# A change to a kernel

A Trainium2 kernel in raw Bass for eight cores. Each change is traced through the code before it is run; then its result is given, and at the end why.

## The inputs

From the reference program:

~~~python
D_MODEL = 1024
BATCH = 8
SEQ = 2048
DEPTH = 1
HEAD_DIM = 64
N_HEADS_A = 8
N_KV_A = 2
N_HEADS_B = 8
N_KV_B = 2
WIDTH_A = N_HEADS_A * HEAD_DIM
WIDTH_B = N_HEADS_B * HEAD_DIM
MIX_WIDTH = WIDTH_A + WIDTH_B
KV_A = N_KV_A * HEAD_DIM
KV_B = N_KV_B * HEAD_DIM
SPLIT_SIZES = (WIDTH_A, KV_A, KV_A, WIDTH_A, WIDTH_B, KV_B, KV_B, WIDTH_B)
IN_COLS = sum(SPLIT_SIZES)
Q_BLOCK = 128
WINDOW = 128
GRID_W = 64
ROPE_THETA = 10000.0
N_BUCKETS = 32
MAX_DISTANCE = 128
EPS = 1e-6
MASK_VALUE = -1e30
def setup_inputs(seed: int = 0) -> dict:
    key = jax.random.key(seed)
    ks = jax.random.split(key, 14)
    f32 = jnp.float32
    x = jax.random.normal(ks[0], (BATCH, SEQ, D_MODEL), f32)
    c = jax.random.normal(ks[1], (BATCH, D_MODEL), f32)
    w_ada = jax.random.normal(ks[2], (DEPTH, D_MODEL, 3 * D_MODEL), f32) * (0.3 * D_MODEL ** -0.5)
    b_ada = jax.random.normal(ks[3], (DEPTH, 3 * D_MODEL), f32) * 0.01
    g_pre = 1.0 + 0.05 * jax.random.normal(ks[4], (DEPTH, D_MODEL), f32)
    g_post = 1.0 + 0.05 * jax.random.normal(ks[5], (DEPTH, D_MODEL), f32)
    w_in = jax.random.normal(ks[6], (DEPTH, D_MODEL, IN_COLS), f32) * D_MODEL ** -0.5
    qn_a = 1.0 + 0.05 * jax.random.normal(ks[7], (DEPTH, HEAD_DIM), f32)
    kn_a = 1.0 + 0.05 * jax.random.normal(ks[8], (DEPTH, HEAD_DIM), f32)
    sink_b = jax.random.normal(ks[9], (DEPTH, N_HEADS_B), f32)
    w_out = jax.random.normal(ks[10], (DEPTH, MIX_WIDTH, D_MODEL), f32) * MIX_WIDTH ** -0.5
    rel_table = jax.random.normal(ks[11], (N_BUCKETS, N_HEADS_B), f32) * 0.5
    return {"x": x, "c": c, "w_ada": w_ada, "b_ada": b_ada, "g_pre": g_pre,
            "g_post": g_post, "w_in": w_in, "qn_a": qn_a, "kn_a": kn_a,
            "sink_b": sink_b, "w_out": w_out, "rel_table": rel_table}
~~~

## The kernel

This version passes the check below. Parts that the changes do not touch are left out, as marked.

~~~python
import contextlib
import numpy as np
import concourse.bass as bass
import concourse.mybir as mybir
from concourse.bass_utils import run_bass_kernel_spmd
F32 = mybir.dt.float32
BF16 = mybir.dt.bfloat16
AF = mybir.ActivationFunctionType
ALU = mybir.AluOpType
AX = mybir.AxisListType
S = 2048
D = 1024
NT = 16
KC = 8
# ... lines 15 to 46 left out
def build_program():
    nc = bass.Bass("TRN2", target_bir_lowering=False)
    def din(name, shape):
        return nc.dram_tensor(name, list(shape), F32, kind="ExternalInput").ap()
# ... lines 51 to 74 left out
    with contextlib.ExitStack() as stack:
        TOTAL_WORDS = 52880
        big = stack.enter_context(nc.sbuf_tensor("big", [128, TOTAL_WORDS], F32))
        psum = stack.enter_context(nc.psum_tensor("psum", [128, 8, 512], F32))
        def sem(name):
            return stack.enter_context(nc.semaphore(name))
# ... lines 81 to 92 left out
        o_X = region(1024)
# ... lines 94 to 99 left out
        def f32v(o, n, parts=slice(0, 128)):
            return big[parts, o:o + n]
        def bf16v(o, nwords, parts=slice(0, 128)):
            return big[parts, o:o + nwords].bitcast(BF16)
        hT = bf16v(o_hT, 8192).rearrange("p (k t) -> p k t", k=8)
        GT = bf16v(o_G, 8192).rearrange("p (k t) -> p k t", k=8)
        QKA = bf16v(o_QKA, 5120).rearrange("p (k t) -> p k t", k=5)
        QB = bf16v(o_QB, 4096).rearrange("p (k t) -> p k t", k=4)
        KB = bf16v(o_KB, 1024)
        V = bf16v(o_V, 2048).rearrange("p (b d) -> p b d", b=16)
        BT = f32v(o_BT, 3072).rearrange("p (h j) -> p h j", h=8)
        GG = f32v(o_GG, 1024)
        Wqkv = bf16v(o_W, 3584).rearrange("p (k n) -> p k n", k=8)
        wslot = [bf16v(o_W + i * 512, 512).rearrange("p (k n) -> p k n", k=8) for i in range(12)]
        woslot = [bf16v(o_W + i * 512, 512) for i in range(12)]
        wgate = bf16v(o_W + 7 * 512, 2048).rearrange("p (k n) -> p k n", k=8)
        grow = big[0:1, o_W + 1024:o_W + 2048]
        SLOT_KB, SLOT_QB, SLOT_GB = 7, (8, 9, 10, 11), (0, 1, 2, 3)
        SLOT_GA = (4, 5, 6, 4)
        SLOT_WO = (0, 1, 5, 6, 2, 3, 7, 8)
# ... lines 120 to 130 left out
        cact_bf = bf16v(small(4), 4)
# ... lines 132 to 141 left out
        sinkb = f32v(small(8), 8)
        nsink = f32v(small(8), 8)
        nm = f32v(small(128), 128)
        den = f32v(small(128), 128)
        es = f32v(small(128), 128)
        ones_f = f32v(small(128), 128)
# ... lines 148 to 162 left out
        oh = big[0:32, o_BT + 8:o_BT + 520]
        frow = big[0:8, o_BT + 520:o_BT + 1032]
        madd = big[0:8, o_BT + 1032:o_BT + 1544]
        PT = [bf16v(o_A + i * 512, 512).rearrange("p (u q) -> p u q", u=2) for i in range(4)]
# ... lines 167 to 172 stand in the diff
        ytile = [f32v(o_QKA + i * 1024, 1024) for i in range(3)]
        xr = [f32v(o_QB + i * 1024, 1024) for i in range(3)]
        junk5 = PT[0]
        def bank(b, parts=slice(0, 128)):
            return psum[parts, b, :]
        def bank_bf(b):
            return psum[:, b, :].bitcast(BF16)
        lo, hi = slice(0, 64), slice(64, 128)
        d_c, d_bada, d_gpre, d_gains, d_rope = sem("d_c"), sem("d_bada"), sem("d_gpre"), sem("d_gains"), sem("d_rope")
        d_rel, d_oh, d_madd, d_sink, d_cbf = sem("d_rel"), sem("d_oh"), sem("d_madd"), sem("d_sink"), sem("d_cbf")
        d_scr, d_bt, d_bgate, d_gpost = sem("d_scr"), sem("d_bt"), sem("d_bgate"), sem("d_gpost")
        d_wada = [sem(f"d_wada{i}") for i in range(4)]
        d_wgate = sem("d_wgate")
        d_xt = [sem(f"d_xt{i}") for i in range(NXT)]
        d_wqk, d_wv = sem("d_wqk"), sem("d_wv")
        d_slot = [sem(f"d_slot{i}") for i in range(12)]
        d_wo = [sem(f"d_wo{i}") for i in range(8)]
        d_shuf = [sem(f"d_shuf{i}") for i in range(12)]
        d_ptb = [sem(f"d_ptb{i}") for i in range(2)]
        d_xr = [sem(f"d_xr{i}") for i in range(3)]
        d_out = [sem(f"d_out{i}") for i in range(3)]
        s_init, s_cexp, s_cact, s_mod, s_a1 = sem("s_init"), sem("s_cexp"), sem("s_cact"), sem("s_mod"), sem("s_a1")
        s_sq1, s_ln1, s_rstd, s_xn, s_T, s_hT = sem("s_sq1"), sem("s_ln1"), sem("s_rstd"), sem("s_xn"), sem("s_T"), sem("s_hT")
        s_rtab, s_brow, s_frow, s_nsink = sem("s_rtab"), sem("s_brow"), sem("s_frow"), sem("s_nsink")
        s_rmm, s_rsq, s_rss, s_rln, s_rrq = sem("s_rmm"), sem("s_rsq"), sem("s_rss"), sem("s_rln"), sem("s_rrq")
# ... lines 198 to 204 stand in the diff
        s_bp0 = sem("s_bp0")
        s_y, s_ysq, s_yln, s_yrstd, s_yt, s_yadd = sem("s_y"), sem("s_ysq"), sem("s_yln"), sem("s_yrstd"), sem("s_yt"), sem("s_yadd")
        def rope_banks(r):
# ... lines 208 to 259 stand in the diff
            e.dma_start(out=c_sb, in_=cT_d).then_inc(d_c, 16)
            e.dma_start(out=badaT, in_=badaT_d).then_inc(d_bada, 16)
            e.dma_start(out=gpreT, in_=gpreT_d).then_inc(d_gpre, 16)
# ... lines 263 to 269 left out
            e.dma_start(out=sinkb, in_=bass.AP(sink_d.tensor, 0, [[0, 128], [1, 8]])).then_inc(d_sink, 16)
# ... lines 271 to 273 left out
            for nt in range(4):
                for tb in range(NXT + 4 * nt, min(NXT + 4 * nt + 4, NT)):
# ... lines 276 to 282 left out
                if nt == 2:
                    e.wait_ge(d_scr, 16)
                    e.dma_start(out=BT, in_=bass.AP(scr_t, 127, [[511, 128], [65536, 8], [1, 384]])).then_inc(d_bt, 16)
            e.dma_start(out=GG[0:1, :], in_=gpost_d).then_inc(d_gpost, 16)
            for n in range(NT):
                for hb in range(2):
                    e.wait_ge(s_bn, 2 * n + hb + 1)
                    if n == 0:
                        e.wait_ge(s_bp0, hb + 1)
# ... lines 292 to 299 stand in the diff
            for tb in range(NT):
                e.wait_ge(s_yadd, tb + 1)
                e.dma_start(out=out_v[tb], in_=ytile[tb % 3]).then_inc(d_out[tb % 3], 16)
                if tb + 3 < NT:
                    e.dma_start(out=xr[tb % 3], in_=x_v[tb + 3]).then_inc(d_xr[tb % 3], 16)
            for i in range(3):
                e.wait_ge(d_out[i], 16 * len(range(i, NT, 3)))
        def sp_shuffle(e, r, nt):
            tsl = slice(nt * 512, (nt + 1) * 512)
            st = stage[r % 2]
            e.wait_ge(s_rst, r + 1)
            for q in range(4):
                if r % 3 == 0:
                    d0 = 64 * (q % 2) + 32 * (q // 2)
                    e.dma_start(out=QKA[d0:d0 + 32, 4, tsl], in_=st[32 * q:32 * q + 32, 0, :]).then_inc(d_shuf[r], 16)
                else:
                    for s in range(2):
                        d0 = 64 * (q // 2) + 32 * s
                        e.dma_start(out=QKA[d0:d0 + 32, 2 * (r % 3 - 1) + q % 2, tsl], in_=st[32 * q:32 * q + 32, s, :]).then_inc(d_shuf[r], 16)
        def pool_program(e):
# ... lines 320 to 324 left out
            for i in range(5):
                e.dma_start(out=wslot[7 + i], in_=win_v[:, :, 896 + i * 128:1024 + i * 128]).then_inc(d_slot[7 + i], 16)
# ... lines 327 to 334 left out
            for i in range(4):
                e.dma_start(out=wslot[SLOT_GB[i]], in_=win_v[:, :, 2048 + i * 128:2176 + i * 128]).then_inc(d_slot[SLOT_GB[i]], 16)
                if i < 3:
                    e.dma_start(out=wslot[SLOT_GA[i]], in_=win_v[:, :, 1536 + i * 128:1664 + i * 128]).then_inc(d_slot[SLOT_GA[i]], 16)
            for n in range(NT):
# ... lines 340 to 353 stand in the diff
                    e.wait_ge(s_g2, 2)
                    for ch in range(4, 8):
                        e.dma_start(out=woslot[SLOT_WO[ch]], in_=wout_v[:, ch, :]).then_inc(d_wo[ch], 16)
        def pool_rope(e, r):
# ... lines 358 to 361 left out
            if r % 3 == 0:
                e.tensor_tensor(out=a[lo, 0, :], in0=a[lo, 0, :], in1=b[lo, 0, :], op=ALU.subtract).then_inc(s_radd, 1)
                e.wait_ge(s_radd, 2 * r + 1)
                e.tensor_tensor(out=a[hi, 0, :], in0=a[hi, 0, :], in1=b[hi, 0, :], op=ALU.add).then_inc(s_radd, 1)
            else:
                e.tensor_tensor(out=a[:, 0, :], in0=a[:, 0, :], in1=b[:, 0, :], op=ALU.subtract).then_inc(s_radd, 1)
                e.tensor_tensor(out=a[:, 1, :], in0=a[:, 1, :], in1=b[:, 1, :], op=ALU.add).then_inc(s_radd, 1)
        def pool_b_norm(e, n, hb):
            c0, c1 = keys(n)
            jsl = slice(128 * c0, 128 * c1)
            i0 = 8 * n + 4 * hb
            e.wait_ge(s_br, 2 * n + hb + 1)
            if n == 0:
                e.memset(P4[hb][:, :, 0:128], 0.0).then_inc(s_bp0, 1)
            if n >= 1:
                e.wait_ge(d_ptb[hb], 16 * n)
            e.tensor_tensor(out=P4[hb][:, :, jsl], in0=s4[hb][:, :, jsl], in1=den[:, i0:i0 + 4].unsqueeze(2).broadcast_to([128, 4, 128 * (c1 - c0)]),
                            op=ALU.mult).then_inc(s_bn, 1)
        def pe_program(e):
# ... lines 381 to 386 left out
            for cb in range(4):
                e.wait_ge(d_wada[cb], 16)
                for j in range(4):
                    fc = cb * 4 + j
                    for kc in range(KC):
                        mm = e.matmul(bank(7)[:, fc:fc + 1], wab[cb][:, kc, j * 128:(j + 1) * 128], cact_bf[:, kc:kc + 1],
                                      start=(kc == 0), stop=(kc == KC - 1))
                mm.then_inc(s_mod, 1)
            pe_transpose(e, 0, (2, 3))
            e.wait_ge(s_frow, 1)
            for nt in range(4):
# ... lines 398 to 409 left out
                else:
                    pe_pre(e, 0)
                    pe_rope_sum(e, r + 2)
                    for i in range(1, len(pre_jobs)):
# ... lines 414 to 438 stand in the diff
                if 4 * nt + f >= 2:
                    e.wait_ge(s_hT, 2 * (4 * nt + f - 1))
                for i in range(4):
                    e.wait_ge(s_xn, 4 * nt + i + 1)
                    for k in range(2):
                        kc = 2 * f + k
                        mm = e.transpose(tps[:, k, i * 128:(i + 1) * 128], xn[i][:, kc * 128:(kc + 1) * 128], ident_bf)
                mm.then_inc(s_T, 1)
        def pe_rope_proj(e, r, nt):
            ba, bb = rope_banks(r)
            tsl = slice(nt * 512, (nt + 1) * 512)
# ... lines 450 to 458 left out
            else:
                c0 = 128 + 256 * (r % 3 - 1)
                cols = ((ba, c0), (bb, c0 + 128))
            for b, c0 in cols:
                for kc in range(KC):
                    mm = e.matmul(bank(b), Wqkv[:, kc, c0:c0 + 128], hT[:, kc, tsl], start=(kc == 0), stop=(kc == KC - 1))
# ... lines 465 to 474 left out
        def pe_v(e, i):
# ... lines 476 to 478 left out
            if i >= 1:
                e.wait_ge(s_vev, i)
            for half in range(2):
                tb = 2 * i + half
                for kc in range(KC):
                    mm = e.matmul(bank(7)[:, half * 256:(half + 1) * 256], hT[:, kc, tb * 128:(tb + 1) * 128], Wqkv[:, kc, 640:896],
                                  start=(kc == 0), stop=(kc == KC - 1))
            mm.then_inc(s_v, 1)
        def pe_pre(e, i):
            k, j, nt = pre_jobs[i]
            slot = SLOT_KB if k == "kb" else SLOT_QB[j]
            if nt == 0:
                e.wait_ge(d_slot[slot], 16)
            if i < 2:
                e.wait_ge(s_hT, 32)
            if i >= 2:
                e.wait_ge(s_pfe, i - 1)
            for kc in range(KC):
                mm = e.matmul(bank(i % 2), wslot[slot][:, kc, :], hT[:, kc, nt * 512:(nt + 1) * 512], start=(kc == 0), stop=(kc == KC - 1))
            mm.then_inc(s_pf, 1)
        def pe_a_qk(e, i):
            hp, qc, kb = itersA[i]
            sL, sU = a_banks(i)
            if hp == 0 and qc == 0 and kb % 4 == 0:
                e.wait_ge(d_shuf[3 * (kb // 4)], 64)
# ... lines 504 to 510 stand in the diff
            if i >= 2:
                e.wait_ge(s_exp, i - 1)
            qsl, ksl = slice(qc * 512, (qc + 1) * 512), slice(kb * 128, (kb + 1) * 128)
            e.matmul(bank(sL), QKA[lo, 4, ksl], QKA[lo, hp, qsl], start=True, stop=True)
            e.matmul(bank(sU), QKA[hi, 4, ksl], QKA[hi, hp, qsl], start=True, stop=True).then_inc(s_qk, 1)
        def pe_a_pv(e, i):
            hp, qc, kb = itersA[i]
            g = i // NT
            pt = PT[i % 4]
            st, sp_ = (kb == 0), (kb == NT - 1)
            if i == 0:
                e.wait_ge(s_rt, n_rt(12))
                e.wait_ge(s_vev, 8)
            if kb == 0 and g >= 1:
                e.wait_ge(s_apc, 2 * g)
            e.wait_ge(s_exp, i + 1)
            e.matmul(bank(OB1, lo), V[:, kb, 0:64], pt[:, 0, :], start=st, stop=sp_)
# ... lines 528 to 614 stand in the diff
                e.wait_ge(s_yt, tb - 1)
            for n in range(2):
                for ch in range(8):
                    mm = e.matmul(bank(b0 + n), GT[:, ch, tb * 128:(tb + 1) * 128], woslot[SLOT_WO[ch]][:, n * 512:(n + 1) * 512],
                                  start=(ch == 0), stop=(ch == 7))
            mm.then_inc(s_y, 1)
        def act_program(e):
            e.wait_ge(d_c, 16)
            e.activation(out=e_sb, in_=c_sb, func=AF.Exp, scale=-1.0).then_inc(s_cexp, 1)
            e.wait_ge(s_init, 6)
            act_x(e, 0)
            for nt in range(4):
# ... lines 627 to 633 left out
                act_rope_sq(e, r + 2)
                act_rope_rq(e, r + 1)
                act_v(e, 2 * nt + 1)
# ... lines 637 to 653 stand in the diff
                e.wait_ge(s_y, tb + 1)
                e.activation(out=junk5, in_=yps, func=AF.Square, accum_out=ss5[:, tb:tb + 1]).then_inc(s_ysq, 1)
                e.wait_ge(s_ysq, tb + 1)
                e.activation(out=rstd5[:, tb:tb + 1], in_=ss5[:, tb:tb + 1], func=AF.Ln, scale=1.0 / D, bias=4 * EPS).then_inc(s_yln, 1)
                e.wait_ge(s_yln, tb + 1)
                e.activation(out=rstd5[:, tb:tb + 1], in_=rstd5[:, tb:tb + 1], func=AF.Exp, scale=-0.5).then_inc(s_yrstd, 1)
        def act_x(e, nt):
            for tb in range(4 * nt, 4 * nt + 4):
# ... lines 662 to 664 left out
                e.activation(out=junk, in_=xt[tb % NXT], func=AF.Square, accum_out=ss1[:, tb:tb + 1]).then_inc(s_sq1, 1)
            bsl = slice(4 * nt, 4 * nt + 4)
            e.wait_ge(s_sq1, 4 * nt + 4)
            e.activation(out=rstd1[:, bsl], in_=ss1[:, bsl], func=AF.Ln, scale=1.0 / D, bias=EPS).then_inc(s_ln1, 1)
            e.wait_ge(s_ln1, nt + 1)
            e.activation(out=rstd1[:, bsl], in_=rstd1[:, bsl], func=AF.Exp, scale=-0.5).then_inc(s_rstd, 1)
# ... lines 671 to 679 left out
        def act_rope_rq(e, r):
# ... lines 681 to 683 left out
            e.activation(out=rq[r % 2], in_=bank(6), func=AF.Ln, scale=1.0 / 64, bias=EPS).then_inc(s_rln, 1)
            e.wait_ge(s_rln, r + 1)
            e.activation(out=rq[r % 2], in_=rq[r % 2], func=AF.Exp, scale=-0.5).then_inc(s_rrq, 1)
        def act_v(e, i):
            e.wait_ge(s_v, i + 1)
            e.activation(out=V[:, 2 * i:2 * i + 2, :], in_=bank(7).rearrange("p (b d) -> p b d", b=2), func=AF.Copy).then_inc(s_vev, 1)
        def act_pre(e, i):
            k, j, nt = pre_jobs[i]
            tsl = slice(nt * 512, (nt + 1) * 512)
            e.wait_ge(s_pf, i + 1)
            if i == 0:
                e.wait_ge(s_xn, NT)
            e.activation(out=KB[:, tsl] if k == "kb" else QB[:, j, tsl], in_=bank(i % 2), func=AF.Copy).then_inc(s_pfe, 1)
        def act_a_exp(e, i):
            sL, sU = a_banks(i)
            e.wait_ge(s_qk, i + 1)
            if i == 0:
                e.wait_ge(s_rt, n_rt(12))
            if i >= 4:
# ... lines 703 to 725 stand in the diff
            e.memset(ones_f, 1.0).then_inc(s_init, 1)
            e.memset(ss1, 0.0).then_inc(s_init, 1)
            e.memset(ss5, 0.0).then_inc(s_init, 1)
            e.memset(den, 0.0).then_inc(s_init, 1)
            e.memset(nm, 0.0).then_inc(s_init, 1)
            e.wait_ge(s_cexp, 1)
            e.tensor_scalar(out=e_sb, in0=e_sb, scalar1=1.0, scalar2=1.0, op0=ALU.add, op1=ALU.mult).then_inc(s_cact, 1)
# ... lines 733 to 737 left out
            e.tensor_copy(out=cact_bf, in_=cact_f).then_inc(s_cact, 1)
            dve_xn(e, 0)
            e.wait_ge(d_sink, 16)
            e.tensor_scalar(out=nsink, in0=sinkb, scalar1=-1.0, scalar2=1.0, op0=ALU.mult, op1=ALU.mult).then_inc(s_nsink, 1)
            e.wait_ge(s_brow, 1)
            e.wait_ge(d_madd, 16)
            e.scalar_tensor_tensor(out=frow, in0=bank(6, slice(0, 8)), scalar=8.0, in1=madd, op0=ALU.mult, op1=ALU.add).then_inc(s_frow, 1)
# ... lines 745 to 747 left out
            e.tensor_tensor(out=modT, in0=bank(7)[:, 0:16], in1=badaT[:, 0:16], op=ALU.add).then_inc(s_a1, 1)
            e.wait_ge(s_a1, 1)
            e.scalar_tensor_tensor(out=a1, in0=modT[:, 8:16], scalar=1.0, in1=gpreT, op0=ALU.add, op1=ALU.mult).then_inc(s_a1, 1)
# ... lines 751 to 764 left out
                dve_rope_out(e, r + 2)
            e.wait_ge(s_rst, 12)
            e.wait_ge(d_shuf[10], 128)
# ... lines 768 to 799 stand in the diff
                e.wait_ge(s_yrstd, tb + 1)
                if tb >= 3:
                    e.wait_ge(d_out[yi], 16 * (tb // 3))
                e.scalar_tensor_tensor(out=ytile[yi].rearrange("p (u q) -> p u q", u=2), in0=psum[:, b0:b0 + 2, :], scalar=rstd5[:, tb:tb + 1],
                                       in1=GG.rearrange("p (u q) -> p u q", u=2), op0=ALU.mult, op1=ALU.mult).then_inc(s_yt, 1)
# ... lines 805 to 810 stand in the diff
                e.wait_ge(s_T, 4 * nt)
            for i in range(4):
                tb = 4 * nt + i
                e.tensor_scalar_mul(out=xn[i], in0=xt[tb % NXT], scalar1=rstd1[:, tb:tb + 1]).then_inc(s_xn, 1)
        def dve_hT(e, nt):
            for kc in range(KC):
                if kc % 2 == 0:
                    e.wait_ge(s_T, 4 * nt + kc // 2 + 1)
                src = bank_bf((kc // 2) % 2).rearrange("p (k t) -> p k t", k=2)
                e.tensor_scalar(out=hT[:, kc, nt * 512:(nt + 1) * 512], in0=src[:, kc % 2, :], scalar1=a1[:, kc:kc + 1], scalar2=modT[:, kc:kc + 1],
                                op0=ALU.mult, op1=ALU.add).then_inc(s_hT, 1)
        def dve_rope_t(e, r, nt):
            ba, bb = rope_banks(r)
            tsl = slice(nt * 512, (nt + 1) * 512)
# ... lines 825 to 830 left out
            if r % 3 == 0:
                g = gains[:, 2:3]
                e.scalar_tensor_tensor(out=a[:, 0, :], in0=bank(ba), scalar=g, in1=cosT[:, tsl], op0=ALU.mult, op1=ALU.mult).then_inc(s_rt, 1)
                e.scalar_tensor_tensor(out=b[lo, 0, :], in0=bank(ba, hi), scalar=g[hi], in1=sinT[hi, tsl], op0=ALU.mult, op1=ALU.mult).then_inc(s_rt, 1)
                e.scalar_tensor_tensor(out=b[hi, 0, :], in0=bank(ba, lo), scalar=g[lo], in1=sinT[lo, tsl], op0=ALU.mult, op1=ALU.mult).then_inc(s_rt, 1)
            else:
# ... lines 837 to 839 left out
                e.scalar_tensor_tensor(out=a[:, 1, :], in0=bank(bb), scalar=gs, in1=cosT[:, tsl], op0=ALU.mult, op1=ALU.mult).then_inc(s_rt, 1)
                e.scalar_tensor_tensor(out=b[:, 1, :], in0=bank(ba), scalar=gf, in1=sinT[:, tsl], op0=ALU.mult, op1=ALU.mult).then_inc(s_rt, 1)
# ... lines 842 to 850 left out
        def dve_a_copy(e, g):
            e.wait_ge(s_pv, NT * (g + 1))
            if g >= 1:
                e.wait_ge(s_ap, 6 * g)
            e.tensor_copy(out=Rs, in_=bank(OB2)).then_inc(s_apc, 1)
            e.tensor_copy(out=Os, in_=bank(OB1)).then_inc(s_apc, 1)
        def dve_a_recip(e, g, k):
            qsl = slice(128 * k, 128 * k + 128)
            if k == 0:
                e.wait_ge(s_apc, 2 * g + 2)
            e.reciprocal(out=Rs[:, qsl], in_=Rs[:, qsl]).then_inc(s_ap, 1)
        def dve_a_post(e, g):
# ... lines 863 to 909 stand in the diff
            e.wait_ge(s_bex, 4 * k + 4)
            e.wait_ge(s_bes, k + 1)
            e.tensor_tensor(out=den[:, i0:i0 + 4], in0=den[:, i0:i0 + 4], in1=es[:, i0:i0 + 4], op=ALU.add).then_inc(s_bden, 1)
            e.wait_ge(s_bden, k + 1)
            e.reciprocal(out=den[:, i0:i0 + 4], in_=den[:, i0:i0 + 4]).then_inc(s_br, 1)
        def dve_b_out(e, n):
# ... lines 916 to 923 stand in the diff
            def _(e):
                sp_program(e)
            @block.gpsimd
            def _(e):
                pool_program(e)
            @block.tensor
            def _(e):
                pe_program(e)
            @block.scalar
            def _(e):
                act_program(e)
            @block.vector
            def _(e):
# ... lines 937 to 939 left out
def _host_inputs(x, c, w_ada, b_ada, g_pre, g_post, w_in, qn_a, kn_a, sink_b, w_out, rel_table):
# ... lines 941 to 955 left out
    qa, ka, va, ga = w_in[:, 0:512], w_in[:, 512:640], w_in[:, 640:768], w_in[:, 768:1280]
    qb, kb, vb, gb = w_in[:, 1280:1792], w_in[:, 1792:1920], w_in[:, 1920:2048], w_in[:, 2048:2560]
# ... lines 958 to 1002 left out
~~~

## The check

Each version is built for the chip and then run in the instruction-level simulator with its race detector on. The run must end, and the outputs must be finite and agree with the reference within bounds. A version can fail by a data race, a semaphore race, a deadlock, NaN or inf, wrong values, a read of memory that it has not written, or a refusal by the build. The simulator fills memory that was never written with NaN and refuses most reads of bytes that still belong to an earlier tile. The race detector takes semaphore waits and drains, with what follows from them, as order. Queue order serves between TensorE's matmuls and transposes, except in the row-tile case below; on another engine it does not order a compute instruction's write after an earlier compute instruction's read, whatever the distance. It also counts as data races, when nothing orders them, two engines on one PSUM bank and 32-partition quadrant, reads included; two matmuls from different row tiles of one tiling mode into one bank and quadrant; and two Pool instructions in which different Q7 cores both read or both write the same 16 partitions, the cores being counted from each operand's start partition. A wait on an engine's compute instruction covers its earlier compute instructions. Most reads of SBUF or PSUM bytes last written under another tensor's name are refused, padding included.

## Change 1, to the kernel above

~~~diff
--- before.py
+++ after.py
@@ -167,6 +167,7 @@
         Os = f32v(o_A + 2048, 512)
         Rs = f32v(o_A + 2560, 512)
         etmp = [f32v(o_A + 3072 + i * 512, 512) for i in range(2)]
+        xg = [f32v(o_X + i * 512, 512) for i in range(2)]
         s4 = [f32v(o_B + i * 1536, 1536).rearrange("p (h j) -> p h j", h=4) for i in range(2)]
         P4 = [bf16v(o_B + 3072 + i * 768, 768).rearrange("p (h j) -> p h j", h=4) for i in range(2)]
         PTB = [bf16v(o_B + 4608 + i * 1536, 1536).rearrange("p (b q) -> p b q", b=24) for i in range(2)]
@@ -198,7 +199,7 @@
         s_rt, s_radd, s_rst = sem("s_rt"), sem("s_radd"), sem("s_rst")
         s_v, s_vev, s_pf, s_pfe = sem("s_v"), sem("s_vev"), sem("s_pf"), sem("s_pfe")
         s_qk, s_exp, s_pv, s_apc, s_ap = sem("s_qk"), sem("s_exp"), sem("s_pv"), sem("s_apc"), sem("s_ap")
-        s_f, s_kq, s_tanh, s_gt = sem("s_f"), sem("s_kq"), sem("s_tanh"), sem("s_gt")
+        s_f, s_fev, s_tanh, s_gt = sem("s_f"), sem("s_fev"), sem("s_tanh"), sem("s_gt")
         s_g1, s_gr, s_g2, s_gg = sem("s_g1"), sem("s_gr"), sem("s_g2"), sem("s_gg")
         s_bqk, s_ttr, s_bts, s_bex, s_bes = sem("s_bqk"), sem("s_ttr"), sem("s_bts"), sem("s_bex"), sem("s_bes")
         s_bden, s_br, s_bn, s_bpv, s_bo = sem("s_bden"), sem("s_br"), sem("s_bn"), sem("s_bpv"), sem("s_bo")
@@ -208,52 +209,48 @@
             return (2, 3) if r % 2 == 0 else (4, 5)
         def n_rt(r):
             return 11 * (r // 3) + (0, 3, 7)[r % 3]
-        pre_jobs = [("kb", 0, 0), ("qb", 0, 0), ("qb", 1, 0), ("qb", 2, 0), ("qb", 3, 0), ("kb", 0, 1)]
+        pre_jobs = [("kb", 0, 0), ("qb", 0, 0), ("qb", 1, 0), ("qb", 2, 0), ("qb", 3, 0), ("kb", 0, 1), ("kb", 0, 2), ("kb", 0, 3)]
+        NP = len(pre_jobs)
         itersA = [(hp, qc, kb) for hp in range(4) for qc in range(4) for kb in range(NT)]
         nA = len(itersA)
         def a_banks(i):
             return (0, 1) if i % 2 == 0 else (2, 3)
         OB1, OB2 = 4, 5
-        aux = [[] for _ in range(nA)]
+        nM = nA // 2
+        others = [("gb", 3, 0)]
+        for nt in range(1, 4):
+            others += [("qb", j, nt) for j in range(4)] + [("gb", j, nt) for j in range(4)]
+        work = [[] for _ in range(nM)]
+        feats = []
+        def place(m, job):
+            feats.append(job)
+            work[m].append(job + (0,))
+            work[m + 1].append(job + (1,))
         for G in range(16):
-            b = 16 * G
-            for j in range(4):
-                aux[b + 2 * j].append(("bqk", G, j))
-            if G >= 1:
-                aux[b + 3].append(("bpv", G - 1, 0))
-            aux[b + 8].append(("ga", G // 4, G % 4))
-        for j in range(4):
-            aux[(10, 11, 13, 14)[j]].append(("gb", j, 0))
-        for nt in range(1, 4):
-            todo = ([("kb", 0, nt + 1)] if nt < 3 else []) + [("qb", j, nt) for j in range(4)] + [("gb", j, nt) for j in range(4)]
-            for k, job in enumerate(todo):
-                aux[16 * (4 * nt - 3 + k // 3) + 10 + 2 * (k % 3)].append(job)
-        for n in range(2):
-            aux[16 * (12 + n) + 10].append(("g1", n, 0))
-            aux[16 * (12 + n) + 12].append(("g2", n, 0))
-        aux[nA - 1].append(("bpv", NT - 1, 0))
-        jobs = [(i, k, a, b) for i in range(nA) for k, a, b in aux[i]]
-        number = {}
-        count = {}
-        before = {}
-        bank_of = {}
-        last_in = {6: None, 7: None}
-        turn = 0
-        for i, k, a, b in jobs:
-            kind = "kq" if k in ("kb", "qb") else "g" if k in ("ga", "gb") else k
-            number[(k, a, b)] = count.get(kind, 0)
-            count[kind] = count.get(kind, 0) + 1
-            if k not in ("bqk", "bpv", "g1", "g2"):
-                number[("f", k, a, b)] = count.get("f", 0)
-                count["f"] = count.get("f", 0) + 1
-            if k == "bqk":
-                before[(k, a, b)] = (last_in[6], last_in[7])
-                last_in[6] = last_in[7] = (k, a, b)
-            else:
-                bank_of[(k, a, b)] = 6 + turn
-                before[(k, a, b)] = last_in[6 + turn]
-                last_in[6 + turn] = (k, a, b)
-                turn = 1 - turn
+            m0 = 8 * G
+            if G == 0:
+                place(m0, ("gb", 0, 0))
+                place(m0 + 2, ("gb", 1, 0))
+            else:
+                for k in range(2):
+                    if 2 * (G - 1) + k < len(others):
+                        place(m0 + 2 * k, others[2 * (G - 1) + k])
+            if G == 13:
+                work[m0 + 2].append(("g1", 0, 0, 0))
+                work[m0 + 3].append(("g2", 0, 0, 0))
+            if G == 14:
+                work[m0].append(("g1", 1, 0, 0))
+                work[m0 + 1].append(("g2", 1, 0, 0))
+            place(m0 + 4, ("ga", G // 4, G % 4))
+            if G == 0:
+                place(m0 + 6, ("gb", 2, 0))
+            else:
+                work[m0 + 7].append(("bpv", G - 1, 0, 0))
+        number = {job: k for k, job in enumerate(feats)}
+        gates = [job for job in feats if job[0] in ("ga", "gb")]
+        gate_number = {job: k for k, job in enumerate(gates)}
+        in_bank6 = [w[0:3] for ws in work for w in ws if w[3] == 0] + [("bpv", NT - 1, 0)]
+        order6 = {job: k for k, job in enumerate(in_bank6)}
         def keys(n):
             return (1 if n == 0 else 0), (2 if n == NT - 1 else 3)
         def sp_program(e):
@@ -292,8 +289,8 @@
                     if n >= 2:
                         e.wait_ge(s_bpv, n - 1)
                     e.dma_start_transpose(out=PTB[n % 2][:, 12 * hb:12 * hb + 12, :], in_=P4[hb].rearrange("p h j -> p (h j)")).then_inc(d_ptb[hb], 16)
-                if n == 11:
-                    e.wait_ge(s_gt, number[("gb", 3, 3)] + 1)
+                if n == 12:
+                    e.wait_ge(s_fev, number[("gb", 3, 3)] + 1)
                     e.dma_start(out=grow, in_=bgate_d).then_inc(d_bgate, 16)
             for tb in range(3):
                 e.dma_start(out=xr[tb], in_=x_v[tb]).then_inc(d_xr[tb], 16)
@@ -340,14 +337,15 @@
                 for hb in range(2):
                     pool_b_norm(e, n, hb)
                 if n == 4:
-                    e.wait_ge(s_f, number[("f", "ga", 0, 3)] + 1)
+                    e.wait_ge(s_f, number[("ga", 0, 3)] + 1)
                     e.dma_start(out=wslot[SLOT_GA[3]], in_=win_v[:, :, 1920:2048]).then_inc(d_slot[SLOT_GA[3]], 16)
                 if n == 11:
-                    e.wait_ge(s_f, number[("f", "gb", 3, 3)] + 1)
+                    e.wait_ge(s_f, number[("qb", 3, 3)] + 1)
                     e.dma_start(out=wgate, in_=wada_v[:, :, 2048:2560]).then_inc(d_wgate, 16)
+                if n == 12:
+                    e.wait_ge(s_f, number[("gb", 3, 3)] + 1)
                     for ch in range(4):
                         e.dma_start(out=woslot[SLOT_WO[ch]], in_=wout_v[:, ch, :]).then_inc(d_wo[ch], 16)
-                if n == 12:
                     e.wait_ge(s_g1, 1)
                     e.dma_start(out=wgate, in_=wada_v[:, :, 2560:3072]).then_inc(d_wgate, 16)
                 if n == 14:
@@ -414,25 +412,28 @@
                         pe_pre(e, i)
             pe_a_qk(e, 0)
             pe_a_qk(e, 1)
-            for i in range(nA):
-                if i + 2 < nA:
-                    pe_a_qk(e, i + 2)
-                pe_a_pv(e, i)
-                for k, a, b in aux[i]:
-                    if k == "bqk":
-                        pe_b_qk(e, a, b)
-                    elif k == "bpv":
+            for m in range(nM):
+                if m + 1 < nM:
+                    pe_a_qk(e, 2 * m + 2)
+                    pe_a_qk(e, 2 * m + 3)
+                pe_b_qk(e, m // 8, m % 8)
+                pe_a_pv(e, 2 * m)
+                pe_a_pv(e, 2 * m + 1)
+                for k, a, b, part in work[m]:
+                    if k == "bpv":
                         pe_b_pv(e, a)
                     elif k == "g1":
                         pe_gate(e, a)
                     elif k == "g2":
                         pe_gate_bcast(e, a)
                     else:
-                        pe_feat(e, k, a, b)
+                        pe_feat(e, k, a, b, part)
             for ch in range(8):
                 e.wait_ge(d_wo[ch], 16)
             for tb in range(NT):
                 pe_out(e, tb)
+                if tb == 3:
+                    pe_b_pv(e, NT - 1)
         def pe_transpose(e, nt, fills):
             for f in fills:
                 tps = bank_bf(f % 2).rearrange("p (k t) -> p k t", k=2)
@@ -504,7 +505,7 @@
             if hp % 2 == 0 and kb == 0:
                 e.wait_ge(d_shuf[3 * qc + 1 + hp // 2], 128)
             if i == 0:
-                e.wait_ge(s_pfe, 6)
+                e.wait_ge(s_pfe, NP)
             if i == 1:
                 e.wait_ge(s_rt, n_rt(11))
                 e.wait_ge(s_rsq, 11)
@@ -528,87 +529,75 @@
             e.matmul(bank(OB1, hi), V[:, kb, 64:128], pt[:, 1, :], start=st, stop=sp_)
             e.matmul(bank(OB2, lo), ones_bf, pt[:, 0, :], start=st, stop=sp_)
             e.matmul(bank(OB2, hi), ones_bf, pt[:, 1, :], start=st, stop=sp_).then_inc(s_pv, 1)
-        def pe_wait_aux_bank(e, job, b):
-            prev = before[job][b - 6] if job[0] == "bqk" else before[job]
-            if prev is None:
-                if b == 6:
-                    e.wait_ge(s_rln, 12)
-                else:
-                    e.wait_ge(s_vev, 8)
-            elif prev[0] == "bqk":
-                e.wait_ge(s_ttr, 2 * number[prev] + b - 5)
-            elif prev[0] == "bpv":
-                e.wait_ge(s_bo, number[prev] + 1)
-            elif prev[0] == "g1":
-                e.wait_ge(s_gr, 2 * number[prev] + 1)
-            elif prev[0] == "g2":
-                e.wait_ge(s_gg, number[prev] + 1)
-            elif prev[0] in ("kb", "qb"):
-                e.wait_ge(s_kq, number[prev] + 1)
-            else:
-                e.wait_ge(s_gt, number[prev] + 1)
-        def pe_feat(e, k, j, nt):
-            b = bank_of[(k, j, nt)]
-            if k == "kb":
-                slot = SLOT_KB
-            elif k == "qb":
+        def pe_wait_bank6(e, job):
+            k = order6[job]
+            if k == 0:
+                e.wait_ge(s_rln, 12)
+                return
+            kind, a, b = in_bank6[k - 1]
+            if kind == "bpv":
+                e.wait_ge(s_bo, a + 1)
+            elif kind == "g1":
+                e.wait_ge(s_gr, 2 * a + 1)
+            elif kind == "g2":
+                e.wait_ge(s_gg, a + 1)
+            else:
+                e.wait_ge(s_fev, number[(kind, a, b)] + 1)
+        def pe_feat(e, k, j, nt, part):
+            if k == "qb":
                 slot = SLOT_QB[j]
             elif k == "gb":
                 slot = SLOT_GB[j]
-                if nt == 0:
+                if nt == 0 and part == 0:
                     e.wait_ge(d_slot[slot], 16)
             else:
                 slot = SLOT_GA[j]
-                if nt == 0:
+                if nt == 0 and part == 0:
                     e.wait_ge(d_slot[slot], 32 if j == 3 else 16)
-            pe_wait_aux_bank(e, (k, j, nt), b)
+            if part == 0:
+                pe_wait_bank6(e, (k, j, nt))
+            for kc in range(4 * part, 4 * part + 4):
+                mm = e.matmul(bank(6), wslot[slot][:, kc, :], hT[:, kc, nt * 512:(nt + 1) * 512], start=(kc == 0), stop=(kc == KC - 1))
+            if part == 1:
+                mm.then_inc(s_f, 1)
+        def pe_gate(e, n):
+            e.wait_ge(d_wgate, 16 * (n + 1))
+            pe_wait_bank6(e, ("g1", n, 0))
             for kc in range(KC):
-                mm = e.matmul(bank(b), wslot[slot][:, kc, :], hT[:, kc, nt * 512:(nt + 1) * 512], start=(kc == 0), stop=(kc == KC - 1))
-            mm.then_inc(s_f, 1)
-        def pe_gate(e, n):
-            b = bank_of[("g1", n, 0)]
-            e.wait_ge(d_wgate, 16 * (n + 1))
-            pe_wait_aux_bank(e, ("g1", n, 0), b)
-            for kc in range(KC):
-                mm = e.matmul(bank(b, slice(0, 1)), cact_bf[:, kc:kc + 1], wgate[:, kc, :], start=(kc == 0), stop=(kc == KC - 1))
+                mm = e.matmul(bank(6, slice(0, 1)), cact_bf[:, kc:kc + 1], wgate[:, kc, :], start=(kc == 0), stop=(kc == KC - 1))
             mm.then_inc(s_g1, 1)
         def pe_gate_bcast(e, n):
-            b = bank_of[("g2", n, 0)]
-            pe_wait_aux_bank(e, ("g2", n, 0), b)
+            pe_wait_bank6(e, ("g2", n, 0))
             e.wait_ge(s_gr, 2 * n + 2)
-            e.matmul(bank(b), ones_f[0:1, :], grow[:, n * 512:(n + 1) * 512], start=True, stop=True).then_inc(s_g2, 1)
-        def pe_b_qk(e, n, j):
+            e.matmul(bank(6), ones_f[0:1, :], grow[:, n * 512:(n + 1) * 512], start=True, stop=True).then_inc(s_g2, 1)
+        def pe_b_qk(e, n, h):
+            j, parts = 2 * (h // 4) + h % 2, (lo, hi)[(h // 2) % 2]
             c0, c1 = keys(n)
-            w = 128 * (c1 - c0)
             ksl = slice(128 * (n - 1 + c0), 128 * (n - 1 + c1))
             qsl = slice(128 * n, 128 * (n + 1))
-            pe_wait_aux_bank(e, ("bqk", n, j), 6)
-            pe_wait_aux_bank(e, ("bqk", n, j), 7)
-            if j == 0:
-                if n == 0:
-                    e.wait_ge(s_pfe, 6)
-                if n % 4 == 0 and n >= 4:
-                    e.wait_ge(s_kq, number[("qb", 3, n // 4)] + 1)
-                if n in (7, 11):
-                    e.wait_ge(s_kq, number[("kb", 0, (n + 1) // 4)] + 1)
-            e.matmul(bank(6)[:, 0:w], QB[lo, j, qsl], KB[lo, ksl], start=True, stop=True)
-            e.matmul(bank(7)[:, 0:w], QB[hi, j, qsl], KB[hi, ksl], start=True, stop=True).then_inc(s_bqk, 1)
+            if n == 0 and h == 0:
+                e.wait_ge(s_pfe, NP)
+                e.wait_ge(s_vev, 8)
+            else:
+                e.wait_ge(s_ttr, 8 * n + h)
+            if h == 0 and n % 4 == 0 and n >= 4:
+                e.wait_ge(s_fev, number[("qb", 3, n // 4)] + 1)
+            e.matmul(bank(7)[:, 0:128 * (c1 - c0)], QB[parts, j, qsl], KB[parts, ksl], start=True, stop=True).then_inc(s_bqk, 1)
         def pe_b_pv(e, n):
-            b = bank_of[("bpv", n, 0)]
             c0, c1 = keys(n)
             pt = PTB[n % 2].rearrange("p (g u j c) q -> p g u j c q", g=2, u=2, j=2)
-            pe_wait_aux_bank(e, ("bpv", n, 0), b)
+            pe_wait_bank6(e, ("bpv", n, 0))
             for hb in range(2):
                 e.wait_ge(d_ptb[hb], 16 * (n + 1))
             for c in range(c0, c1):
                 for u, parts in ((0, lo), (1, hi)):
-                    mm = e.matmul(bank(b, parts), V[:, n - 1 + c, 128 + 64 * u:192 + 64 * u], pt[:, :, u, :, c, :], start=(c == c0), stop=(c == c1 - 1))
+                    mm = e.matmul(bank(6, parts), V[:, n - 1 + c, 128 + 64 * u:192 + 64 * u], pt[:, :, u, :, c, :], start=(c == c0), stop=(c == c1 - 1))
             mm.then_inc(s_bpv, 1)
         def pe_out(e, tb):
             b0 = 0 if tb % 2 == 0 else 2
             if tb % 4 == 0:
                 e.wait_ge(s_ap, 6 * (13 + tb // 4))
-                e.wait_ge(s_bo, min(tb + 4, NT))
+            e.wait_ge(s_bo, tb + 1)
             if tb < 2:
                 e.wait_ge(s_exp, nA - 1 + tb)
             if tb >= 2:
@@ -637,17 +626,15 @@
                 act_rope_rq(e, r + 2)
             for i in range(len(pre_jobs)):
                 act_pre(e, i)
-            for i in range(nA + 4):
-                if i < nA:
-                    act_a_exp(e, i)
-                if 2 <= i < nA + 2:
-                    for k, a, b in aux[i - 2]:
-                        if k in ("ga", "gb"):
+            for m in range(nM + 1):
+                if m < nM:
+                    act_a_exp(e, 2 * m)
+                    act_a_exp(e, 2 * m + 1)
+                if m >= 1:
+                    act_b_exp(e, (m - 1) // 8, (m - 1) % 8)
+                    for k, a, b, part in work[m - 1]:
+                        if k in ("ga", "gb") and part == 1:
                             act_tanh(e, k, a, b)
-                if 3 <= i < nA + 3:
-                    for k, a, b in aux[i - 3]:
-                        if k == "bqk":
-                            act_b_exp(e, a, b)
             for tb in range(NT):
                 b0 = 0 if tb % 2 == 0 else 2
                 yps = psum[:, b0:b0 + 2, :]
@@ -703,23 +690,20 @@
                 e.wait_ge(s_pv, i - 3)
             e.activation(out=PT[i % 4], in_=psum[:, sL:sL + 2, :], func=AF.Exp, scale=0.125).then_inc(s_exp, 1)
         def act_tanh(e, k, j, nt):
-            m = number[(k, j, nt)]
-            e.wait_ge(s_f, number[("f", k, j, nt)] + 1)
-            if m >= 2:
-                e.wait_ge(s_gt, m - 1)
-            e.activation(out=etmp[m % 2], in_=bank(bank_of[(k, j, nt)]), func=AF.Tanh, scale=0.5).then_inc(s_tanh, 1)
-        def act_b_exp(e, n, j):
-            hb, jj = j // 2, j % 2
+            g = gate_number[(k, j, nt)]
+            e.wait_ge(s_fev, number[(k, j, nt)] + 1)
+            if g >= 2:
+                e.wait_ge(s_gt, g - 1)
+            e.activation(out=etmp[g % 2], in_=xg[g % 2], func=AF.Tanh, scale=0.5).then_inc(s_tanh, 1)
+        def act_b_exp(e, n, h):
             c0, c1 = keys(n)
             jsl = slice(128 * c0, 128 * c1)
-            i0 = 8 * n + 4 * hb
-            e.wait_ge(s_ttr, 2 * (4 * n + j) + 2)
-            for u in range(2):
-                h = 2 * u + jj
-                e.activation(out=s4[hb][:, h, jsl], in_=s4[hb][:, h, jsl], func=AF.Exp, scale=-1.0, bias=nm[:, i0 + h:i0 + h + 1],
-                             accum_out=den[:, i0 + h:i0 + h + 1]).then_inc(s_bex, 1)
-            if jj == 1:
-                e.wait_ge(s_bts, 2 * n + hb + 1)
+            t = s4[h // 4][:, h % 4, jsl]
+            e.wait_ge(s_ttr, 8 * n + h + 1)
+            e.activation(out=t, in_=t, func=AF.Exp, scale=-1.0, bias=nm[:, 8 * n + h:8 * n + h + 1], accum_out=den[:, 8 * n + h:8 * n + h + 1]).then_inc(s_bex, 1)
+            if h % 4 == 3:
+                i0 = 8 * n + h - 3
+                e.wait_ge(s_bts, 2 * n + h // 4 + 1)
                 e.activation(out=es[:, i0:i0 + 4], in_=es[:, i0:i0 + 4], func=AF.Exp).then_inc(s_bes, 1)
         def dve_program(e):
             e.memset(ones_bf, 1.0).then_inc(s_init, 1)
@@ -768,32 +752,30 @@
             e.wait_ge(d_shuf[11], 128)
             e.wait_ge(d_bt, 16)
             e.wait_ge(s_nsink, 1)
-            for i in range(nA + 6):
-                g, kb = i // NT, i % NT
-                if i < nA and kb == NT - 1:
-                    dve_a_copy(e, g)
-                if i < nA:
-                    for k, a, b in aux[i]:
-                        if k == "bqk":
-                            dve_b_scores(e, a, b)
-                        elif k == "bpv":
-                            dve_b_out(e, a)
-                        elif k == "g1":
-                            dve_gate_row(e, a)
-                        elif k == "g2":
-                            dve_gate_copy(e, a)
-                        elif k in ("kb", "qb"):
-                            dve_kq(e, k, a, b)
-                        else:
-                            dve_gt(e, k, a, b)
-                if g >= 1 and kb < 4:
-                    dve_a_recip(e, g - 1, kb)
-                if g >= 1 and kb == 4:
-                    dve_a_post(e, g - 1)
-                if 5 <= i < nA + 5:
-                    for k, a, b in aux[i - 5]:
-                        if k == "bqk" and b % 2 == 1:
-                            dve_b_den(e, a, b // 2)
+            for m in range(nM + 5):
+                G, k8 = m // 8, m % 8
+                if m < nM:
+                    dve_b_scores(e, G, k8)
+                if m < nM and k8 == 7:
+                    dve_a_copy(e, G)
+                for k, a, b, part in (work[m] if m < nM else ()):
+                    if k == "bpv":
+                        dve_b_out(e, a)
+                    elif k == "g1":
+                        dve_gate_row(e, a)
+                    elif k == "g2":
+                        dve_gate_copy(e, a)
+                    elif part == 1:
+                        dve_feat(e, k, a, b)
+                if G >= 1 and k8 < 4:
+                    dve_a_recip(e, G - 1, k8)
+                if G >= 1 and k8 == 4:
+                    dve_a_post(e, G - 1)
+                for k, a, b, part in (work[m - 2] if 2 <= m < nM + 2 else ()):
+                    if k in ("ga", "gb") and part == 1:
+                        dve_gt(e, k, a, b)
+                if m >= 2 and m - 2 < nM and (m - 2) % 4 == 3:
+                    dve_b_den(e, (m - 2) // 8, ((m - 2) % 8) // 4)
             for tb in range(NT):
                 b0 = 0 if tb % 2 == 0 else 2
                 yi = tb % 3
@@ -805,6 +787,8 @@
                 e.wait_ge(s_yt, tb + 1)
                 e.wait_ge(d_xr[yi], 16 * (tb // 3 + 1))
                 e.tensor_tensor(out=ytile[yi], in0=ytile[yi], in1=xr[yi], op=ALU.add).then_inc(s_yadd, 1)
+                if tb == 3:
+                    dve_b_out(e, NT - 1)
         def dve_xn(e, nt):
             e.wait_ge(s_rstd, nt + 1)
             if nt >= 1:
@@ -863,47 +847,49 @@
             hp, qc = g // 4, g % 4
             qsl = slice(qc * 512, (qc + 1) * 512)
             e.wait_ge(s_ap, 6 * g + 4)
-            e.wait_ge(s_gt, number[("ga", hp, qc)] + 1)
+            e.wait_ge(s_gt, gate_number[("ga", hp, qc)] + 1)
             e.tensor_tensor(out=Rs, in0=Rs, in1=GT[:, hp, qsl], op=ALU.mult).then_inc(s_ap, 1)
             e.wait_ge(s_ap, 6 * g + 5)
             e.tensor_tensor(out=GT[:, hp, qsl], in0=Os, in1=Rs, op=ALU.mult).then_inc(s_ap, 1)
-        def dve_kq(e, k, j, nt):
+        def dve_feat(e, k, j, nt):
             tsl = slice(nt * 512, (nt + 1) * 512)
-            e.wait_ge(s_f, number[("f", k, j, nt)] + 1)
-            e.tensor_copy(out=KB[:, tsl] if k == "kb" else QB[:, j, tsl], in_=bank(bank_of[(k, j, nt)])).then_inc(s_kq, 1)
+            e.wait_ge(s_f, number[(k, j, nt)] + 1)
+            if k == "qb":
+                e.tensor_copy(out=QB[:, j, tsl], in_=bank(6)).then_inc(s_fev, 1)
+            else:
+                g = gate_number[(k, j, nt)]
+                if g >= 2:
+                    e.wait_ge(s_gt, g - 1)
+                e.tensor_copy(out=xg[g % 2], in_=bank(6)).then_inc(s_fev, 1)
         def dve_gt(e, k, j, nt):
-            m = number[(k, j, nt)]
-            ch = j if k == "ga" else 4 + j
-            e.wait_ge(s_tanh, m + 1)
-            e.scalar_tensor_tensor(out=GT[:, ch, nt * 512:(nt + 1) * 512], in0=etmp[m % 2], scalar=1.0, in1=bank(bank_of[(k, j, nt)]),
+            g = gate_number[(k, j, nt)]
+            e.wait_ge(s_tanh, g + 1)
+            e.scalar_tensor_tensor(out=GT[:, j if k == "ga" else 4 + j, nt * 512:(nt + 1) * 512], in0=etmp[g % 2], scalar=1.0, in1=xg[g % 2],
                                    op0=ALU.add, op1=ALU.mult).then_inc(s_gt, 1)
         def dve_gate_row(e, n):
             nsl = slice(n * 512, (n + 1) * 512)
             e.wait_ge(d_bgate, 16)
             e.wait_ge(d_gpost, 16)
             e.wait_ge(s_g1, n + 1)
-            e.tensor_tensor(out=grow[:, nsl], in0=bank(bank_of[("g1", n, 0)], slice(0, 1)), in1=grow[:, nsl], op=ALU.add).then_inc(s_gr, 1)
+            e.tensor_tensor(out=grow[:, nsl], in0=bank(6, slice(0, 1)), in1=grow[:, nsl], op=ALU.add).then_inc(s_gr, 1)
             e.wait_ge(s_gr, 2 * n + 1)
             e.tensor_tensor(out=grow[:, nsl], in0=grow[:, nsl], in1=GG[0:1, nsl], op=ALU.mult).then_inc(s_gr, 1)
         def dve_gate_copy(e, n):
             e.wait_ge(s_g2, n + 1)
-            e.tensor_copy(out=GG[:, n * 512:(n + 1) * 512], in_=bank(bank_of[("g2", n, 0)])).then_inc(s_gg, 1)
-        def dve_b_scores(e, n, j):
-            hb, jj = j // 2, j % 2
+            e.tensor_copy(out=GG[:, n * 512:(n + 1) * 512], in_=bank(6)).then_inc(s_gg, 1)
+        def dve_b_scores(e, n, h):
+            hb = h // 4
             c0, c1 = keys(n)
             jsl = slice(128 * c0, 128 * c1)
-            e.wait_ge(s_bqk, 4 * n + j + 1)
-            if n >= 1:
+            e.wait_ge(s_bqk, 8 * n + h + 1)
+            if n >= 1 and h % 4 == 0:
                 e.wait_ge(s_bn, 2 * (n - 1) + hb + 1)
-            for u in range(2):
-                h = 2 * u + jj
-                col = 4 * hb + h
-                e.tensor_tensor_reduce(out=s4[hb][:, h, jsl], in0=bank(6 + u)[:, 0:128 * (c1 - c0)], in1=BT[:, col, jsl], scale=-0.125,
-                                       scalar=nsink[:, col:col + 1], op0=ALU.add, op1=ALU.min, accum_out=nm[:, 8 * n + col:8 * n + col + 1]).then_inc(s_ttr, 1)
-            if jj == 1:
-                i0 = 8 * n + 4 * hb
-                e.wait_ge(s_ttr, 2 * (4 * n + j) + 2)
-                e.tensor_tensor(out=es[:, i0:i0 + 4], in0=nm[:, i0:i0 + 4], in1=sinkb[:, 4 * hb:4 * hb + 4], op=ALU.add).then_inc(s_bts, 1)
+            e.tensor_tensor_reduce(out=s4[hb][:, h % 4, jsl], in0=bank(7)[:, 0:128 * (c1 - c0)], in1=BT[:, h, jsl], scale=-0.125,
+                                   scalar=nsink[:, h:h + 1], op0=ALU.add, op1=ALU.min, accum_out=nm[:, 8 * n + h:8 * n + h + 1]).then_inc(s_ttr, 1)
+            if h % 4 == 3:
+                i0 = 8 * n + h - 3
+                e.wait_ge(s_ttr, 8 * n + h + 1)
+                e.tensor_tensor(out=es[:, i0:i0 + 4], in0=nm[:, i0:i0 + 4], in1=sinkb[:, h - 3:h + 1], op=ALU.add).then_inc(s_bts, 1)
         def dve_b_den(e, n, hb):
             i0 = 8 * n + 4 * hb
             k = 2 * n + hb
@@ -916,8 +902,8 @@
             nsl = slice(128 * n, 128 * (n + 1))
             e.wait_ge(s_bpv, n + 1)
             if n % 4 == 0:
-                e.wait_ge(s_gt, number[("gb", 3, n // 4)] + 1)
-            e.tensor_tensor(out=GT[:, 4:8, nsl], in0=bank(bank_of[("bpv", n, 0)]).rearrange("p (j q) -> p j q", j=4), in1=GT[:, 4:8, nsl],
+                e.wait_ge(s_gt, gate_number[("gb", 3, n // 4)] + 1)
+            e.tensor_tensor(out=GT[:, 4:8, nsl], in0=bank(6).rearrange("p (j q) -> p j q", j=4), in1=GT[:, 4:8, nsl],
                             op=ALU.mult).then_inc(s_bo, 1)
         with nc.Block() as block:
             @block.sync
~~~

### Trace

1. Hunks in order.
- 167: new `xg`, two f32 tiles of 512 words at `o_X`.
- 198: `s_kq` becomes `s_fev`.
- 208: eight pre jobs (all of KB now precedes attention); `aux` becomes `work` over 128 double iterations; feature jobs split into parts 0 and 1; `order6`, `gate_number`.
- 292: the bias load into `grow` moves to n == 12 on `s_fev`.
- 340: Pool reloads re-timed on `s_f`.
- 414: PE loop over m; `pe_b_pv(15)` moves after `pe_out(3)`.
- 504: wait NP.
- 528: bank 6 takes features, gates and bpv; bank 7 takes one B head at a time; `pe_out` waits `s_bo` tb+1.
- 637, 703: ACT order; tanh from `xg`; one head per `act_b_exp`.
- 768, 805, 863, 916: DVE order, `dve_feat`, one-head `dve_b_scores`, late `dve_b_out(15)`.

2. Does the schedule fit? `others` holds 1 + 24 = 25 jobs. At G=1 it yields indices 0, 1, and at G=13 only index 24 (gb 3,3) at m=104,105. G=14 places none, so g1/g2 of n=1 at m=112,113 do not fall inside an open group; g1/g2 of n=0 sit at 106,107, after part 1 at 105. ga is at m0+4, m0+5 and bpv at m0+7; gb 2,0 is at 6,7. No bank-6 job falls between two parts. `feats` is appended in execution order, so `number` agrees with `s_f` and `s_fev`. The largest index is 127, inside `work`.

3. Bank 6 reuse. Job 0 waits `s_rln` 12, the last Ln read of bank 6. Each later job waits its predecessor's evacuation: `s_fev`, `s_bo` a+1, `s_gr` 2a+1 or `s_gg` a+1, each posted by the DVE reader. ACT no longer reads bank 6. A group held open from m to m+1 would be disturbed by a `start` in bank 6, and step 2 found no bank-6 job of any kind between its two parts; the Trainium skill's PSUM page confines that clearing to the one bank.

4. Bank 7: lo and hi heads are different row tiles in one bank. `e.wait_ge(s_ttr, 8 * n + h)` puts the DVE read of the previous head before each matmul, so the earlier one has finished. The first waits `s_vev` 8. Head mapping: h=6 gives j=2, parts hi, `s4[1][:, 2]`; the old form had hb=1, u=1, jj=0, col 6. Same. h=1: j=0+1, lo; the same as u=0, jj=1.

5. Does `xg` have safe bytes? Two tiles take 1024 words, exactly `region(1024)`. The other names on `o_X` stand in left-out lines. If they are x tiles, the last reads are covered: ACT pre job 0 waits `s_xn` NT, `pe_a_qk(0)` waits `s_pfe` 8, and `dve_feat` waits `s_f`. Write against earlier reads: `dve_feat` of gate g waits `s_gt` g-1, the end of gate g-2, which itself waited tanh. Gate reads follow `s_tanh` g+1, and tanh followed `s_fev`, so the DVE read of its own write is semaphore-ordered.

6. Can that wait on `s_gt` block DVE on its own later work? Gate 0 has part 1 at m=1 and its `dve_gt` at m=3; gate 2 has part 1 at m=5. Gates 1, 3: 3 and 7. Later gates are spaced so that g-2 lies at least four iterations back, more than two. It closes. `etmp` reuse in tanh has the same wait.

7. Steady cycle at m=40. PE: qk(82) needs exp(80), qk(83) exp(81). ACT reaches exp(80) after b_exp(38) and tanh of `work[38]`, which need DVE iteration 38, which needs PE iteration 38. exp(81) needs pv(77), also PE iteration 38. b_qk(40) needs scores(39) on DVE, after iteration 38's tail: gt of `work[36]` and possibly den, needing ACT iteration 37. All point backwards.

8. Softmax chain. scores(n, h=0) waits `s_bn` 2(n-1)+1. den(n-1,0) runs at m=8(n-1)+5, Pool follows, before 8n. den waits `s_bex` 4k+4; ACT posts one per head, four per half. `es` waits `s_bts` 2n+h//4+1. bpv(G-1) at 8G+7 needs den(G-1,1) at 8G+1, then both transposes. Transposes for n wait `s_bpv` n-1, already past.

9. Feature consumers. b_qk n=4 (m=32) needs qb 3,1: index 4, G=3. n=8: index 12, G=7; n=12: index 20, G=11. b_out(0) at m=15 needs gb 3,0 at G=1, gt at 11. b_out(4) at 47 needs index 8, G=5, gt 43; b_out(12) at 111 needs gt at 107. a_post(g) at 8g+12 needs ga's gt at 8g+7. All are earlier.

10. Weight slots. `wgate` covers slots 7 to 10; at n=11 Pool waits qb 3,3's `s_f` and KB is finished before attention. woslots 0, 1, 5, 6 wait gb 3,3 at m=105, after ga(2,3) at 93. `grow` is slots 2, 3, after `s_fev` of gb 3,3. Cycle question at n=12: g1 (m=106) needs `d_wgate` 16 from n=11 and `d_bgate`, which needs transposes of n=12, hence den(12,1) at DVE 105, placed before 106. Pool then waits `s_g1` 1 and reloads `wgate` for m=112; norms of n=13, needed at scores m=112, follow. Closed.

11. Prologue. Pre jobs 6 and 7 alternate banks 0, 1 on `s_pfe` i-1; `s_hT` 32 was waited by job 0. `pe_a_qk(0)` waits 8. KB words for nt 2, 3 are now written earlier; any alias of `o_KB` is in left-out lines, though `s_xn` NT precedes them.

12. Tail. DVE runs to m=132: den(15,1) at 129, recips 128 to 131, post(15) at 132. `pe_out(0..3)` need `s_bo` at most 4, of which 15 come from the loop. Then bpv(15) waits `s_bo` 15 and `d_ptb` 256; DVE runs `dve_b_out(15)` after tb=3. `pe_out(3)` needs only `s_yt` 2, so no cycle. `pe_out(15)` waits `s_bo` 16. GT block 15 is written while other blocks are read. Banks 0 to 3 wait `s_exp` 255, 256, as before.

13. Operands: `xg` and `etmp` both start at partition 0; bank 6 is the only PSUM input of each DVE instruction. DVE copies into `xg` write SBUF f32.

14. No fault is met in the printed lines. The riskiest new access is DVE overwriting `xg[g % 2]`, closed by `e.wait_ge(s_gt, g - 1)`; next is the shared bank 7, closed by the `s_ttr` wait. What remains is unseen aliasing at `o_X` and `o_KB`. The forecast is a pass.

Verdict before the run: it passes the check (chance of passing: 84 in 100).

### Result

The version passed the check. It also gave the right result on a Trainium2 chip.

## Why change 1 passed

A near version deadlocked:

~~~text
DeadlockException: Deadlock detected!
simulate(): machine quiescent with 5 timeline(s) still parked — deadlock:
  Core 0: PL waits for DVE, DVE waits for PE, PE waits for SP, SP waits for PL.
  Core 0: PL is stuck at I-507 (EventSemaphore, just before kernel.py:377): s_br (Sem214) is 31 and must be >= 32. DVE I-7139 (Reciprocal, kernel.py:898) would add 1, but comes 9 instructions after I-7130, where DVE is stuck.
  Core 0: DVE is stuck at I-7130 (EventSemaphore, just before kernel.py:904): s_bpv (Sem216) is 15 and must be >= 16. PE I-4205 (Matmult, kernel.py:594) would add 1, but comes 4 instructions after I-4201, where PE is stuck.
[cut]
~~~

From that version to this one (the hunks that bear on the fault; 4 others are left out):

~~~diff
--- before.py
+++ after.py
@@ -247,9 +247,8 @@
             else:
                 work[m0 + 7].append(("bpv", G - 1, 0, 0))
-        work[nM].append(("bpv", NT - 1, 0, 0))
         number = {job: k for k, job in enumerate(feats)}
         gates = [job for job in feats if job[0] in ("ga", "gb")]
         gate_number = {job: k for k, job in enumerate(gates)}
-        in_bank6 = [w[0:3] for ws in work for w in ws if w[3] == 0]
+        in_bank6 = [w[0:3] for ws in work for w in ws if w[3] == 0] + [("bpv", NT - 1, 0)]
         order6 = {job: k for k, job in enumerate(in_bank6)}
         def keys(n):
@@ -435,4 +433,6 @@
             for tb in range(NT):
                 pe_out(e, tb)
+                if tb == 3:
+                    pe_b_pv(e, NT - 1)
         def pe_transpose(e, nt, fills):
             for f in fills:
@@ -759,5 +759,5 @@
                 if m < nM and k8 == 7:
                     dve_a_copy(e, G)
-                for k, a, b, part in (work[m] if m <= nM else ()):
+                for k, a, b, part in (work[m] if m < nM else ()):
                     if k == "bpv":
                         dve_b_out(e, a)
@@ -788,4 +788,6 @@
                 e.wait_ge(d_xr[yi], 16 * (tb // 3 + 1))
                 e.tensor_tensor(out=ytile[yi], in0=ytile[yi], in1=xr[yi], op=ALU.add).then_inc(s_yadd, 1)
+                if tb == 3:
+                    dve_b_out(e, NT - 1)
         def dve_xn(e, nt):
             e.wait_ge(s_rstd, nt + 1)
~~~

The place most easily broken is the last B block on the in-order Vector queue. Its last head is scored at m = 127, and `if m >= 2 and m - 2 < nM and (m - 2) % 4 == 3:` runs `dve_b_den(15, 1)` at m = 129. `dve_b_out(15)` must come after that, because it waits on a chain that the reciprocal starts: `s_br` 32, Pool norm, SP transpose, `pe_b_pv(15)`, `s_bpv` 16. The passing version keeps that order: `if tb == 3: dve_b_out(e, NT - 1)` comes after the whole m loop, and PE issues `pe_b_pv(e, NT - 1)` after `pe_out(3)`.

The near version put the job in `work[nM]`, so Vector met `dve_b_out(15)` at m = 128, one iteration before `dve_b_den(15, 1)`; at m = 129 it would still have stood ahead of it, because the `work[m]` loop precedes the den within an iteration. The message shows it: DVE is stuck at I-7130 with `s_bpv` 15, while the Reciprocal I-7139 that would raise `s_br` from 31 to 32 stands 9 instructions later. PL, SP and PE close the ring; PE's wait is likely on `d_ptb[1]`, which the message does not name.

The deciding rule, a strict FIFO queue, is in the Trainium skill's PSUM page, and the message confirms it. The kernel before was protected by distance: block 15's last scores came at i = 246, the den at 251, bpv at 255.

The trace in hindsight. The forecast was right. Step 12 decided it: den(15,1) at m = 129, inside a loop that ends at 132, then `dve_b_out(15)` after tb = 3, with `pe_out(3)` needing `s_yt` 2.

One step is false. Step 13: "bank 6 is the only PSUM input of each DVE instruction"; `dve_b_scores` reads `bank(7)` and `dve_a_copy` reads `bank(OB2)` and `bank(OB1)`. Each printed changed instruction has at most one PSUM input, so the conclusion stands.

Step 14 ranked `xg` and bank 7 as the riskiest places, whereas the near version broke at the tail. Steps 5 and 11 rested on left-out lines for aliases at `o_X` and `o_KB`; the run shows no race there in the simulator, and the chip result was right.

To carry over. When a software-pipelined loop is re-timed, write out the last block's jobs per engine queue, and check that no wait stands ahead of the instruction on the same in-order queue that begins the chain it waits for.
